# A change to a kernel

A Trainium2 kernel in raw Bass. Each change is traced through the code before it is run; then its result is given, and at the end why.

## The inputs

From the reference program:

~~~python
D_MODEL = 1024
BATCH = 1
SEQ = 256
DEPTH = 2
N_BRANCH = 4
HEAD_DIM = 64
BRANCH_WIDTH = D_MODEL // N_BRANCH
N_HEADS = BRANCH_WIDTH // HEAD_DIM
NORM_EPS = 1e-6
RW_DECAY_LORA = 64
RW_AAA_LORA = 64
RW_GATE_LORA = 128
RW_DECAY_SCALE = 0.606531
RW_LN_EPS = 64e-5
SB_BLOCK = 128
RET_CHUNK = 128
RET_GN_EPS = 1e-5
ROPE_BASE = 10000.0
CONV_WIDTH = 31
CONV_LN_EPS = 1e-5
D_FF = 2816
N_EXPERTS = 8
TOP_K = 2
D_FF_EXPERT = 1408
MOE_BLOCK = 256
RW_IN = 3 * BRANCH_WIDTH + RW_DECAY_LORA + RW_AAA_LORA + RW_GATE_LORA
SB_IN = 3 * BRANCH_WIDTH
RET_IN = 4 * BRANCH_WIDTH
CONV_IN = 2 * BRANCH_WIDTH
N_IN = RW_IN + SB_IN + RET_IN + CONV_IN
MIX_SPLITS = [RW_IN, RW_IN + SB_IN, RW_IN + SB_IN + RET_IN]
RW_SPLITS = [BRANCH_WIDTH, 2 * BRANCH_WIDTH, 3 * BRANCH_WIDTH,
             3 * BRANCH_WIDTH + RW_DECAY_LORA, 3 * BRANCH_WIDTH + RW_DECAY_LORA + RW_AAA_LORA]
DEPTH_2 = 1
N_HEADS_2 = 8
N_KV_GROUPS = 2
GROUP_SIZE = N_HEADS_2 // N_KV_GROUPS
CMP_STRIDE = 16
def setup_inputs(seed=0):
    out = dict(first_inputs(seed))
    for name, value in second_inputs(seed + 1).items():
        if name != "x":
            out[name + "_2"] = value
    return out
def setup_inputs(seed=0):
    import zlib
    import numpy as np
    out = dict(_drawn_inputs(seed))
    spreads = {}
    factors = {'rw_w2': 3.013,
     'rw_k_k': 15.136,
     'rw_ln_b': 8.0,
     'sb_q_norm': 3.072,
     'sb_k_norm': 2.737,
     'conv_b': 7.087,
     'conv_ln_b': 8.0,
     'q_norm_gain_2': 8.0,
     'k_norm_gain_2': 8.0,
     'cmp_b1_2': 8.0,
     'lru_ba_2': 64.0,
     'lru_bx_2': 45.236,
     'rel_bias_2': 5.845}
    for name, (base, spread) in spreads.items():
        noise = np.random.default_rng([zlib.crc32(name.encode()), seed]).standard_normal(out[name].shape)
        drawn = base * np.exp(spread * noise) if base else spread * noise
        out[name] = __import__('jax').numpy.asarray(drawn.astype(out[name].dtype))
    for name, factor in factors.items():
        out[name] = (out[name] * factor).astype(out[name].dtype)
    return out
~~~

## The kernel

This version passes the check below. Parts that the changes do not touch are left out, as marked.

~~~python
import concourse.bass as bass
import numpy as np
from concourse import mybir
F32 = mybir.dt.float32
U32 = mybir.dt.uint32
I32 = mybir.dt.int32
F32R = mybir.dt.float32r
ALU = mybir.AluOpType
ACT = mybir.ActivationFunctionType
AX = mybir.AxisListType
P = 128
T = 256
TT2 = T // P
D = 1024
KD = D // P
# ... lines 16 to 45 left out
PCOL = {}
_at = 0
for _name, _n in [("norm_mix", 8), ("norm_ffn", 8), ("mu", 8), ("w0", 2), ("a0", 2), ("k_k", 2), ("k_a", 2),
# ... lines 49 to 55 left out
QCOL = {}
_at = 0
for _name, _n in [("gain", 8), ("q_gain", 1), ("k_gain", 3), ("b1", 4), ("pe", 32), ("w2", 256), ("conv_w", 16),
# ... lines 59 to 65 left out
for _name, _n in [("ident", 128), ("ones", 128), ("eps", 8), ("iota8", 8), ("flip", 128), ("headones", 128), ("swap", 128), ("cos", 256), ("sin", 256),
# ... lines 67 to 72 left out
def constants():
# ... lines 74 to 80 left out
    put("ones", np.ones((P, P), np.float32))
# ... lines 82 to 99 left out
    put("negones", -np.ones((P, P), np.float32))
    same = i[:, None] // CH == i[None, :] // CH
    before = (same & (i[:, None] < i[None, :])).astype(np.float32)
    upto = (same & (i[:, None] <= i[None, :])).astype(np.float32)
# ... lines 104 to 114 left out
        self.sem = {e: nc.alloc_semaphore(f"{e}_steps") for e in ("pe", "act", "dve", "pool", "sp")}
# ... lines 116 to 119 left out
    def done(self, engine, name=None, by=1):
        self.count[engine] += by
        if name:
            assert (self.section, name) not in self.steps, name
            self.steps[self.section, name] = (engine, self.count[engine])
        return self.sem[engine], by
    def after(self, name, section=None):
        engine, n = self.known[section or self.section, name] if self.known is not None else ("pe", 1)
        return self.sem[engine], n
def program(nc, dram, known):
    plan = Plan(nc, known)
    after, done = plan.after, plan.done
# ... lines 132 to 138 left out
    x = sb("x_chan", KD, T).rearrange("p (k t) -> p k t", k=KD)
# ... lines 140 to 149 left out
    banks = {n: nc.alloc_psum_tensor(f"bank_{n}", [P, 512], F32)[:, :] for n in ("P0", "P1", "Z0", "Z1", "O", "C", "Y", "X")}
# ... lines 151 to 153 left out
    C = lambda name, i=0, n=None: col(cst, CCOL, name, i, n)
    eps = lambda name: C("eps", EPS_COL[name], 1)
    ident = C("ident")
    env = dict(nc=nc, plan=plan, after=after, done=done, blk_in=blk_in, blk_used=blk_used, ring=ring, cst=cst, x=x, params=params, router_gain=router_gain, token_rms=token_rms,
               ring_lo=ring_lo, w_hi=w_hi, h_hi=h_hi, h_lo=h_lo, wt=wt, parts=parts, arena=arena, arena_at=arena_at, banks=banks, C=C, eps=eps, ident=ident, dram=dram, col=col)
    loop_sems = {}
    def sem(name, section=None):
# ... lines 161 to 164 left out
    env.update(sem=sem)
    routing, experts = gathered_sections(env)
    run_sections(env, load=load_section(env), mix0=mix_section(env, 0), dense=dense_section(env),
# ... lines 168 to 170 left out
        run_sections(env, overflow=overflow_section(env))
        nc.all_engine_barrier()
    run_sections(env, moe=experts, second=second_section(env))
# ... lines 174 to 213 left out
    pe.matmul(out, hi, x_hi, start=start, stop=False, skip_group_check=True)
    pe.matmul(out, hi, x_lo, start=False, stop=False, skip_group_check=True)
    return pe.matmul(out, lo, x_hi, start=False, stop=stop, skip_group_check=True)
# ... lines 217 to 222 left out
    def __init__(self, env, pe, first, slots=None):
        self.env, self.pe, self.first, self.n, self.unreleased, self.splits = env, pe, first, 0, 0, 0
# ... lines 225 to 236 left out
        self.pe.wait_ge(self.env["sem"]("blocks_lo_parts_written"), self.splits)
# ... lines 238 to 257 left out
    def __init__(self, env, a, first, blocks, section=None, slots=None, raw=0):
        self.raw = raw
        self.slots = slots or env["w_hi"]
        self.env, self.a, self.first, self.blocks, self.n = env, a, first, blocks, 0
        self.done = env["sem"]("blocks_hi_parts_written", section)
    def upto(self, count):
        env, a = self.env, self.a
        for i in range(self.n, min(count - self.raw, len(self.blocks))):
            n = self.first + self.blocks[i]
            slot = n % RING
            a.wait_ge(env["blk_in"][slot], (n // RING + 1) * 16)
            if i >= len(self.slots):
                a.wait_ge(env["blk_used"], self.first + self.blocks[i - len(self.slots)] + 1)
            elif self.first:
                a.wait_ge(env["blk_used"], self.first)
            a.activation(self.slots[i % len(self.slots)], env["ring"][:, slot, :], ACT.Copy)\
             .then_inc(self.done, 1)
            self.n = i + 1
class LoParts:
    def __init__(self, env, v, first, blocks, section=None, slots=None, raw=0):
        self.raw = raw
        self.slots = slots or env["w_hi"]
        self.env, self.v, self.first, self.blocks, self.n = env, v, first, blocks, 0
        self.hi_done = env["sem"]("blocks_hi_parts_written", section)
        self.done = env["sem"]("blocks_lo_parts_written", section)
    def upto(self, count):
        env, v = self.env, self.v
        for i in range(self.n, min(count - self.raw, len(self.blocks))):
            slot = (self.first + self.blocks[i]) % RING
            v.wait_ge(self.hi_done, i + 1)
            v.tensor_tensor(env["ring_lo"][:, slot, :], env["ring"][:, slot, :], self.slots[i % len(self.slots)].bitcast(F32),
                            ALU.subtract).then_inc(self.done, 1)
            self.n = i + 1
RAW = 4
MIX_SPLIT = [n for n in range(RAW, 74) if n not in (42, 43, 44, 45, 60, 61, 64, 65)]
SEC_SPLIT = [*range(RAW, 11), 15, 16, 21, 22, *range(23, 47), *range(55, 63)]
def load_section(env):
    nc, dram, x, ring, banks = env["nc"], env["dram"], env["x"], env["ring"], env["banks"]
    after, done, ident, C = env["after"], env["done"], env["ident"], env["C"]
# ... lines 297 to 300 left out
    def sync(sp):
        sp.dma_start(xin, dram["x"].rearrange("o (a p) d -> p (o a) d", p=P)).then_inc(env["sem"]("x_in"), 16)
        sp.dma_start(env["cst"][:, 0:early], dram["consts"][:, 0:early]).then_inc(env["sem"]("early_constants_in"), 16)
        for l in range(LAYERS):
            sp.dma_start(env["params"][:, l, :], dram["params"][l][:, 0:PMAIN]).then_inc(env["sem"](f"params_{l}_in"), 16)
# ... lines 306 to 309 left out
        pe.wait_ge(env["sem"]("early_constants_in"), 16)
        pe.wait_ge(env["sem"]("x_in"), 16)
# ... lines 312 to 322 left out
def mix_section(env, layer):
    nc, dram, x, banks, h_hi, h_lo = (env[n] for n in ("nc", "dram", "x", "banks", "h_hi", "h_lo"))
    after, done, C, eps, ident, col, plan = (env[n] for n in ("after", "done", "C", "eps", "ident", "col", "plan"))
    first = MIX1_AT if layer else 0
    P0, P1, Z0, Z1, BO, BC, BY, BX = (banks[n] for n in ("P0", "P1", "Z0", "Z1", "O", "C", "Y", "X"))
# ... lines 328 to 330 left out
    prm = env["params"][:, layer]
    R = lambda name, i=0, n=1: col(prm, PCOL, name, i, n)
# ... lines 333 to 349 left out
    sig, av, cumL, eP, eN, eM, kk = (cut(2, T) for _ in range(7))
# ... lines 351 to 357 left out
    rg, acc, scr = (cut(2, T) for _ in range(3))
# ... lines 359 to 369 left out
    S = rflat[:, 0:256].rearrange("p (a j n) -> p a j n", a=2, j=2)
# ... lines 371 to 374 left out
    sqx = merged
    xg = gates[:, 0]
    sqx2 = gates[:, 0]
    if layer == 0:
        env.update(dense_squares=sqx2, dense_xg=gates[:, 1], dense_rms=az[:, 0:T])
    flat = lambda a: a.rearrange("p j t -> p (j t)")
    def sync(sp):
        if layer:
            sp.wait_ge(*after("h2_lo_3", "mix0"))
        sp.dma_start(lora, dram["params"][layer][:, PMAIN:PN]).then_inc(env["sem"]("lora_weights_in"), 16)
        load_blocks(env, sp, first if layer else 3, first + MIX_BLOCKS)
    def gpsimd(g):
        if layer:
            g.wait_ge(*after("h2_lo_3", "mix0"))
        g.memset(praw[:, :, 0:1], 0.0).then_inc(*done("pool", "praw_zeroed"))
        if layer == 0:
# ... lines 391 to 393 left out
    def tensor(pe):
        blocks = Blocks(env, pe, first)
        def project(bank, j, name=None):
            if blocks.n < RAW:
                return blocks.unsplit(bank[:, j * T:(j + 1) * T], xg, None if blocks.n else square_sum)
            hi, lo = blocks.split()
            for k in range(KD):
                if blocks.n == RAW + 1 and k % 2 == 0:
# ... lines 402 to 408 left out
        def project_values():
            for b in range(4):
                hi, lo = blocks.split(2)
                for i in range(2):
                    k = 2 * b + i
                    for a in range(TT2):
                        s = slice(a * P, (a + 1) * P)
                        mm = three_passes(pe, (P0, P1)[a], h_hi[:, k, s], h_lo[:, k, s], hi[:, i, :], lo[:, i, :],
                                          k == 0, k == KD - 1)
                        if (i, a) == (0, 0):
                            blocks.release(mm)
                        if k == KD - 1:
# ... lines 421 to 431 stand in the diff
        def take(bank, reader):
            if bank.tensor.name in readers:
                pe.wait_ge(*after(readers[bank.tensor.name]))
            readers[bank.tensor.name] = reader
        turn = [0]
        def in_proj(name):
            bank = bank_of[turn[0] % 2]
            turn[0] += 1
            take(bank, name)
            for j in range(2):
                mm = project(bank, j)
            mm.then_inc(*done("pe", "p_" + name))
# ... lines 444 to 448 left out
        pe.wait_ge(env["sem"]("lora_weights_in"), 16)
# ... lines 450 to 458 left out
        take(BX, "kk_norm")
        if layer == 0:
            pe.wait_ge(env["sem"]("late_constants_in", "load"), 16)
        pe.wait_ge(*after("kk_sq"))
        pe.matmul(BX, C("headones"), flat(scr), start=True, stop=True).then_inc(*done("pe", "kk_ss"))
# ... lines 464 to 475 left out
        pe.matmul(BC, C("headones"), flat(scr), start=True, stop=True).then_inc(*done("pe", "rkr_sum"))
# ... lines 477 to 482 left out
        take(BX, "sbq_rms")
        pe.wait_ge(*after("sbq_sq"))
        pe.matmul(BX, C("headones"), flat(sbo), start=True, stop=True).then_inc(*done("pe", "sbq_ss"))
        in_proj("conv_a")
        take(BX, "sbk_rms")
        pe.wait_ge(*after("sbk_sq"))
        pe.matmul(BX, C("headones"), flat(sbo), start=True, stop=True).then_inc(*done("pe", "sbk_ss"))
# ... lines 490 to 521 left out
        def gram(c):
# ... lines 523 to 529 left out
            if c % 4 == 0:
                take(BX, f"A_{c // 4}")
            for j in range(2):
                mm = pe.matmul(quad(BX)[:, c % 4, :], KR[:, j, c, 0, :], BK[:, 0, j, c, :], start=(j == 0), stop=(j == 1))
# ... lines 534 to 547 left out
        def squares(g, k):
# ... lines 549 to 557 left out
            if k < 4:
                take(BX, f"MT_{g}_{k}")
                for i in range(4):
                    mm = pe.matmul(quad(BX)[:, i, :], m[i], mt[i], start=True, stop=True)
# ... lines 562 to 606 left out
        pe.matmul(Z1, C("headones"), flat(scr), start=True, stop=True).then_inc(*done("pe", "ret_ss"))
# ... lines 608 to 612 left out
        for j in range(2):
            mm = pe.matmul(Z0[:, 0:T], C("ones"), acc[:, j, :], start=(j == 0), stop=(j == 1))
# ... lines 615 to 619 left out
        for j in range(2):
            mm = pe.matmul(Z1[:, 0:T], C("ones"), scr[:, j, :], start=(j == 0), stop=(j == 1))
# ... lines 622 to 731 left out
                blocks.unreleased += 1
            mm.then_inc(*done("pe", f"p_x_{q}"))
        env[f"mix{layer}_blocks"] = blocks
    def scalar(a):
        def link(ins, name=None):
            ins.then_inc(*done("act", name))
            a.wait_ge(plan.sem["act"], plan.count["act"])
        def act(out, in_, func, name=None, **kw):
            link(a.activation(out, in_, func, **kw), name)
        hi = HiParts(env, a, first, MIX_SPLIT, raw=RAW)
        if layer == 0:
            a.wait_ge(env["sem"]("early_constants_in", "load"), 16)
# ... lines 744 to 754 stand in the diff
        hi.upto(RAW + 2)
        def h_part(name, src):
            for q in range(4):
                a.wait_ge(*after(f"{src}_{q}"))
                act(h_hi[:, 2 * q:2 * q + 2, :], merged[:, 2 * q:2 * q + 2, :], ACT.Copy, f"{name}_{q}")
        h_part("h_hi", "h")
        hi.upto(RAW + 3)
        for q in range(2, 4):
# ... lines 763 to 777 stand in the diff
        a.wait_ge(*after("w0h"))
        a.wait_ge(*after("lora_w"))
        for j in range(2):
            act(sig[:, j, :], Z0[:, j * T:(j + 1) * T], ACT.Tanh, "thw" if j else None, scale=0.5, bias=w0h[:, j:j + 1])
        a.wait_ge(*after("lora_a"))
        for j in range(2):
            act(av[:, j, :], Z1[:, j * T:(j + 1) * T], ACT.Tanh, "tha" if j else None, scale=0.5,
                bias=w0h[:, 2 + j:3 + j])
        a.wait_ge(*after("kk_ss"))
        act(kn, pair(BX), ACT.Sqrt, "kk_norm")
        hi.upto(15)
        a.wait_ge(*after("cum"))
        act(eP, cumL, ACT.Exp, scale=-RW_SCALE)
        act(eN, cumL, ACT.Exp, scale=RW_SCALE)
        act(eM, prev, ACT.Exp, "decays", scale=-RW_SCALE)
# ... lines 793 to 802 left out
        act(acc, rg, ACT.Tanh, "rg_th", scale=0.5)
        a.wait_ge(*after("sbq_ss"))
        act(sbqn, pair(BX), ACT.Sqrt, "sbq_rms", bias=eps("sbq"))
        act(sbo, sbk, ACT.Square, "sbk_sq")
# ... lines 807 to 810 left out
        act(sbkn, pair(BX), ACT.Sqrt, "sbk_rms", scale=1.0 / HD, bias=eps("norm"))
# ... lines 812 to 814 left out
        act(acc, pair(P0), ACT.Tanh, "conv_b", scale=0.5)
        def gate(q):
# ... lines 817 to 820 left out
            act(gates[:, slot, d:d + 2, :], pair((P1, P0)[gturn(q) % 2]), ACT.Tanh, f"gate_{q}", scale=0.5)
# ... lines 822 to 849 left out
        act(scr, rkk, ACT.Square, "ret_sq")
# ... lines 851 to 853 left out
        act(rq, pair(Z1), ACT.Sqrt, "ret_std", scale=1.0 / HD, bias=eps("gn"))
# ... lines 855 to 858 left out
        act(scr, acc, ACT.Square, "conv_sq")
        m_copy(1, 4)
        a.wait_ge(*after("conv_ss"))
        act(at_[:, 0:T], Z1[:, 0:T], ACT.Sqrt, "conv_std", scale=1.0 / T, bias=eps("gn"))
        a.wait_ge(*after("conv_lin"))
        act(scr, acc, ACT.Tanh, "conv_th", scale=0.5)
        for c in range(NCH):
            hh = c // 2
            if c % 2 == 0:
# ... lines 868 to 870 left out
                act(exz, exz, ACT.Exp, scale=-1.0)
# ... lines 872 to 886 left out
        act(small[:, 8:16], small[:, 0:8], ACT.Sqrt, "y_std", scale=1.0 / HD, bias=eps("rwln"))
# ... lines 888 to 892 left out
        if layer:
            hi.upto(68)
            return
        act(small[:, 16:17], C("ones", 0, 1), ACT.Sqrt)
        for q in range(4):
            hi.upto(62 + 2 * q)
            a.wait_ge(*after(f"x_{q}"))
            act(sqx2[:, 2 * q:2 * q + 2, :], x[:, 2 * q:2 * q + 2, :], ACT.Square, f"sqx2_{q}")
            for k in (2 * q, 2 * q + 1):
                act(gates[:, 1, k, :], x[:, k, :], ACT.Identity, f"xg2_{q}" if k % 2 else None, scale=R("norm_ffn", k))
        if layer == 0:
            env["dense_hi_parts"] = HiParts(env, a, DENSE_AT, range(RAW, DENSE_PARTS * EXP_BLOCKS), "dense", raw=RAW)
            env["dense_hi_parts"].upto(RAW + 1)
        a.wait_ge(*after("ssx2", "dense"))
        act(az[:, 0:T], Z1[:, 0:T], ACT.Sqrt, "x2_rms", scale=1.0 / D, bias=eps("norm"))
        h_part("h2_hi", "h2")
    def vector(v):
# ... lines 910 to 917 left out
        MUL, ADD, SUB, MAX = ALU.mult, ALU.add, ALU.subtract, ALU.max
        lo = LoParts(env, v, first, MIX_SPLIT, raw=RAW)
        def h_part(name, hi_name, q):
            v.wait_ge(*after(f"{hi_name}_{q}"))
            k = slice(2 * q, 2 * q + 2)
            tt(h_lo[:, k, :], merged[:, k, :], h_hi[:, k, :].bitcast(F32), SUB, f"{name}_{q}")
        def normed(gain, name, between=None):
            link(v.reciprocal(az[:, 0:T], az[:, 0:T]), name + "_rms")
            for k in range(KD):
                stt(merged[:, k, :], x[:, k, :], R(gain, k), az[:, 0:T], MUL, MUL, f"{name}_{k // 2}" if k % 2 else None)
                if k == 5 and between:
                    between()
                if k % 2 and k > 1:
                    h_part(name + "_lo", name + "_hi", k // 2 - 1)
            h_part(name + "_lo", name + "_hi", 3)
        def scaled_raw(q):
# ... lines 934 to 945 stand in the diff
            lo.upto(2 * q + 4)
            v.wait_ge(*after(f"rw_raw{q}"))
            tt(scr, praw[:, 2 * q:2 * q + 2, 0:T], praw[:, 2 * q:2 * q + 2, 1:T + 1], SUB)
# ... lines 949 to 955 stand in the diff
        v.wait_ge(*after("lora_g_th"))
        ts(pm[:, 5, :], pm[:, 5, :], 0.5, 0.5, MUL, ADD, name="lora_g_in")
        lo.upto(14)
        v.wait_ge(*after("thw"))
        ts(sig, sig, 0.5, 0.5, MUL, ADD)
        if layer == 0:
            v.wait_ge(env["sem"]("late_constants_in", "load"), 16)
        for j in range(2):
            link(v.tensor_tensor_scan(cumL[:, j, :], C("resets"), sig[:, j, :], 0.0, MUL, ADD))
        tt(prev, cumL, sig, SUB, "cum")
        v.wait_ge(*after("tha"))
        ts(av, av, 0.5, 0.5, MUL, ADD)
        for j in range(2):
            ts(kp[:, j, :], av[:, j, :], 1.0, R("k_a", j), SUB, MUL)
        stt(kp, kp, 1.0, pm[:, 2:4, :], ADD, MUL)
        v.wait_ge(*after("kk_norm"))
        for j in range(2):
            stt(scr[:, j, :], pm[:, j, :], R("r_k", j), kp[:, j, :], MUL, MUL, "rkr" if j else None)
# ... lines 974 to 976 left out
        tt(kk, kk, kn, MUL)
# ... lines 978 to 983 left out
        for hh in range(4):
            lo.upto(18 + hh)
            j, b, c0 = hh // 2, (hh % 2) * HD, hh * CH
            tt(KR[b:b + HD, j, :, 0, c0:c0 + CH], chunks(kk, j, b), chunks(eM, j, b), MUL)
            tt(KR[b:b + HD, j, :, 1, c0:c0 + CH], chunks(pm, j, b), chunks(eP, j, b), MUL)
            tt(BK[b:b + HD, 0, j, :, c0:c0 + CH], chunks(kk, j, b), chunks(av, j, b), MUL)
# ... lines 990 to 1004 left out
        def sb_norm(name, i):
# ... lines 1006 to 1010 left out
            else:
                stt(raw, raw, R("sb_q" if name == "sbq" else "sb_k"), rms, MUL, MUL, f"{name}_n")
        lo.upto(26)
        cos, sin = (C(n).unsqueeze(1).broadcast_to([P, 2, T]) for n in ("cos", "sin"))
        for raw, out, bank, swap, name in ((rq, rqr, BO, "swap_q", "rot_q"), (rkk, rkr, BC, "swap_k", "rot_k")):
            tt(out, raw, cos, MUL)
            v.wait_ge(*after(swap))
            tt(scr, pair(bank), sin, MUL, name)
            tt(out, out, scr, ADD, name + "_in")
# ... lines 1020 to 1022 left out
        def taps(first, last):
            for k in range(first, last):
                for j in range(2):
                    w = R("dw", j * TAPS + k)
# ... lines 1027 to 1030 left out
        for c in range(NCH):
# ... lines 1032 to 1034 left out
            if c % 4 == 3:
# ... lines 1036 to 1038 left out
                tt(A, quad(BX), C("negstrict").unsqueeze(1).broadcast_to([P, 4, P]), MUL, f"A_{g}")
# ... lines 1040 to 1044 left out
        def mt_copy(g, k):
            v.wait_ge(*after(f"p_MT_{g}_{k}"))
            link(v.tensor_copy(MT[:, k % 2], quad(BX)), f"MT_{g}_{k}")
# ... lines 1048 to 1059 left out
        def apply(branch, slot, banks2, pairs=range(4)):
            for q in pairs:
# ... lines 1062 to 1068 left out
                else:
                    stt(scr, gt, 1.0, bank, ADD, MUL, f"applied_{branch}_{q}")
                    tt(out, out, scr, ADD, f"merged_{q}" if last else None)
# ... lines 1072 to 1090 left out
        for j in range(2):
            ts(acc[:, j, :], acc[:, j, :], 0.5, R("conv_b", j), MUL, ADD, name="conv_y" if j else None)
# ... lines 1093 to 1102 left out
        for j in range(2):
            stt(rkk[:, j, :], rkk[:, j, :], R("ret_gn", j), rq[:, j, :], MUL, MUL)
# ... lines 1105 to 1115 left out
        for j in range(2):
            stt(acc[:, j, :], acc[:, j, :], R("conv_ln_w", j), at_[:, 0:T], MUL, MUL)
        for j in range(2):
            ts(acc[:, j, :], acc[:, j, :], R("conv_ln_b", j), None, ADD, name="conv_lin" if j else None)
# ... lines 1120 to 1123 left out
        ts(scr, scr, 0.5, 0.5, MUL, ADD)
        tt(acc, acc, scr, MUL, "conv_out")
# ... lines 1126 to 1174 left out
        for j in range(2):
            ts(yT[:, j, :], yT[:, j, :], R("rw_ln_w", j), R("rw_ln_b", j), MUL, ADD)
# ... lines 1177 to 1180 left out
        if layer:
            tt(env["router_gain"], R("router", 0, 64).rearrange("p (k e) -> p k e", k=KD),
               R("norm_ffn", 0, 8).unsqueeze(2).broadcast_to([P, KD, EXPERTS]), MUL, "router_gain")
# ... lines 1184 to 1188 left out
        if layer:
            return
        if layer == 0:
            env["dense_lo_parts"] = LoParts(env, v, DENSE_AT, range(RAW, DENSE_PARTS * EXP_BLOCKS), "dense", raw=RAW)
            env["dense_lo_parts"].upto(RAW + 1)
# ... lines 1194 to 1196 left out
def expert_order():
    order = []
    for g in range(GROUPS):
        order.append(("group", g))
        order += {1: [("down", 0), ("down", 1)], 2: [("down", 2), ("down", 3)], 3: [("down", 4), ("down", 5)],
                  5: [("down", f) for f in range(6, FF_TILES)]}.get(g, [])
# ... lines 1203 to 1205 left out
def gathered_sections(env):
    x, wt, parts, banks, rg, rt = (env[n] for n in ("x", "wt", "parts", "banks", "router_gain", "token_rms"))
    after, done, C, eps, ident, col, plan = (env[n] for n in ("after", "done", "C", "eps", "ident", "col", "plan"))
    P0, P1, Z0, Z1, BO, BC, BY, BX = (banks[n] for n in ("P0", "P1", "Z0", "Z1", "O", "C", "Y", "X"))
# ... lines 1210 to 1213 left out
    gain = lambda k: col(env["params"][:, 1], PCOL, "norm_ffn", k, 1)
    cut = carver(env)
    xg = cut(KD, T)
# ... lines 1217 to 1239 left out
    tm_bank = lambda a, half: (BO, BC, BY, BX)[2 * a + half]
    gather_banks = (P0, P1, Z0, Z1, BO, BC, BY, BX)
    BLOCK_LEAD = 3
    def routing_sync(sp):
        sp.wait_ge(*after("x_3", "dense"))
# ... lines 1245 to 1250 left out
          .then_inc(env["sem"]("vec_stored"), 16)
        sp.wait_ge(*after("parts"))
    def routing_gpsimd(g):
        g.wait_ge(*after("x_3", "mix1"))
        for k in range(KD):
            g.tensor_scalar(xg[:, k, :], x[:, k, :], gain(k), None, ALU.mult).then_inc(*done("pool", f"xg_{k}"))
        g.memset(vec[0:8, :, VEC:VEC + 1], 0.0).then_inc(*done("pool", "vec_end"))
        g.wait_ge(*after("parts"))
    def routing_tensor(pe):
# ... lines 1260 to 1281 left out
        pe.wait_ge(env["sem"]("params2_in"), 16)
# ... lines 1283 to 1288 left out
        pe.matmul(Z0[:, 8:16], C("ones"), chosen[:, 0, :], start=True, stop=False)
        pe.matmul(Z0[:, 8:16], C("strictT"), chosen[:, 1, :], start=False, stop=True)
        pe.matmul(Z0[:, 16:24], C("ones"), chosen[:, 0, :], start=True, stop=False)
        pe.matmul(Z0[:, 16:24], C("ones"), chosen[:, 1, :], start=False, stop=True).then_inc(*done("pe", "ranks"))
        pe.wait_ge(*after("parts"))
    def routing_scalar(a):
        for half in range(2):
            a.wait_ge(*after(f"p_xT_{half}"))
            for t in range(TT2):
                a.activation(squares, tm_bank(t, half), ACT.Square, accum_out=ss[:, half, t:t + 1])\
# ... lines 1299 to 1301 left out
        a.activation(rt, ss[:, 0, :], ACT.Sqrt, scale=1.0 / D, bias=eps("norm")).then_inc(*done("act", "token_root"))
        a.wait_ge(*after("token_rms"))
        for half in range(2):
            for t in range(TT2):
                a.activation(htm[0][:, t, half * 512:(half + 1) * 512], tm_bank(t, half), ACT.Identity, scale=rt[:, t:t + 1])\
# ... lines 1307 to 1322 left out
        MUL, ADD, SUB, MAX = ALU.mult, ALU.add, ALU.subtract, ALU.max
# ... lines 1324 to 1374 left out
    def tensor(pe):
# ... lines 1376 to 1405 left out
        def down(e, f):
            hi, lo = blocks.split(2)
            pe.wait_ge(*after(f"hidT_lo_{e}_{f // 2}"))
            for half, bank in enumerate((BY, BX)):
# ... lines 1410 to 1461 left out
    def scalar(a):
        hi = HiParts(env, a, MOE_AT, range(EXPERTS * EXP_BLOCKS), slots=slots)
        hi.upto(2)
        for n in range(2 * KD):
# ... lines 1466 to 1469 left out
            a.activation(hE[0][:, g * QUAD:(g + 1) * QUAD, k, :],
                         gather_banks[n % 8][:, 0:QUAD * CAP].rearrange("p (e s) -> p e s", e=QUAD), ACT.Identity, scale=gain(k))\
             .then_inc(*done("act", f"hE_hi_{n}"))
        for e in range(EXPERTS):
# ... lines 1474 to 1487 left out
            for half, bank in enumerate((BY, BX)):
                a.activation(ysb[0:CAP, half * 512:(half + 1) * 512], bank[0:CAP, :], ACT.Copy)\
                 .then_inc(*(done("act", f"y_{e}") if half else done("act")))
        env["second_hi_parts"] = HiParts(env, a, SEC_AT, SEC_SPLIT, "second", raw=RAW)
        env["second_hi_parts"].upto(RAW + 2)
    def vector(v):
# ... lines 1494 to 1501 left out
        MUL, ADD, SUB, MAX = ALU.mult, ALU.add, ALU.subtract, ALU.max
        lo = LoParts(env, v, MOE_AT, range(EXPERTS * EXP_BLOCKS), slots=slots)
        lo.upto(1)
        for n in range(2 * KD):
# ... lines 1506 to 1509 left out
            v.scalar_tensor_tensor(out=hE[1][:, g * QUAD:(g + 1) * QUAD, k, :],
                                   in0=gather_banks[n % 8][:, 0:QUAD * CAP].rearrange("p (e s) -> p e s", e=QUAD), scalar=gain(k),
# ... lines 1512 to 1536 left out
        env["second_lo_parts"] = LoParts(env, v, SEC_AT, SEC_SPLIT, "second", raw=RAW)
        env["second_lo_parts"].upto(RAW + 2)
# ... lines 1539 to 1544 left out
def dense_section(env):
    x, banks, h_hi, h_lo = (env[n] for n in ("x", "banks", "h_hi", "h_lo"))
    after, done, ident, plan = (env[n] for n in ("after", "done", "ident", "plan"))
    hid_banks = [banks[n] for n in ("Z0", "P1", "P0")]
    squares, xg, rms = (env[n] for n in ("dense_squares", "dense_xg", "dense_rms"))
# ... lines 1550 to 1557 left out
    def tensor(pe):
        blocks = Blocks(env, pe, DENSE_AT)
        def square_sum(q):
            pe.wait_ge(*after(f"sqx2_{q}", "mix0"))
            for k in (2 * q, 2 * q + 1):
                mm = pe.matmul(banks["Z1"][:, 0:T], env["C"]("ones"), squares[:, k, :], start=(k == 0), stop=(k == KD - 1))
# ... lines 1564 to 1568 left out
        def up(f):
# ... lines 1570 to 1572 left out
            if f == 2:
                pe.wait_ge(*after("x_3", "mix0"))
            if f >= 3:
                pe.wait_ge(*after(f"hid_{f - 3}"))
            for i in range(2):
                if blocks.n < RAW:
                    mm = blocks.unsplit(bank[:, i * T:(i + 1) * T], xg, None if blocks.n else square_sum)
                    continue
                hi, lo = blocks.split()
                for k in range(KD):
                    if blocks.n == RAW + 1 and k % 2 == 0:
# ... lines 1584 to 1611 left out
    def scalar(a):
        hi = env["dense_hi_parts"]
        hi.upto(RAW + 2)
# ... lines 1615 to 1623 left out
    def vector(v):
        lo = env["dense_lo_parts"]
        lo.upto(RAW + 2)
# ... lines 1627 to 1650 left out
def overflow_section(env):
    nc, x, wt, banks, ident, rt = (env[n] for n in ("nc", "x", "wt", "banks", "ident", "token_rms"))
    SLOTS = 3
    sem = lambda name: env["sem"](name, "overflow")
    out_banks = [banks[n] for n in ("O", "C", "Y", "X")]
    up_banks, Z0, Z1 = (banks["P0"], banks["P1"]), banks["Z0"], banks["Z1"]
# ... lines 1657 to 1713 left out
    def scalar(a):
        with a.Fori(0, EXPERTS) as e:
            for g in range(GROUPS):
                a.wait_ge(groups_in, a.snap(e * GROUPS + (g + 1)))
                for t in range(TT2):
                    a.activation(sl[:, t, 0:wide(g)], up_banks[t][:, 0:wide(g)], ACT.Silu, scale=rt[:, t:t + 1]).then_inc(gated, 1)
# ... lines 1720 to 1742 left out
def second_section(env):
    nc, dram, x, banks, h_hi, h_lo = (env[n] for n in ("nc", "dram", "x", "banks", "h_hi", "h_lo"))
    after, done, C, eps, ident, col, plan = (env[n] for n in ("after", "done", "C", "eps", "ident", "col", "plan"))
    P0, P1, Z0, Z1, BO, BC, BY, BX = (banks[n] for n in ("P0", "P1", "Z0", "Z1", "O", "C", "Y", "X"))
# ... lines 1747 to 1751 left out
    R = lambda name, i=0, n=1: col(prm, QCOL, name, i, n)
    sqx = cut(KD, T)
    rms = cut(T)
    q = cut(4, T)
    kk = cut(2, T)
# ... lines 1757 to 1784 left out
    lrec = sqx[:, 0:4]
# ... lines 1786 to 1788 left out
    xg = bass.AP(uc.tensor, uc.offset, [uc.ap[0], [T, KD], [1, T]])
# ... lines 1790 to 1793 left out
    def sync(sp):
        sp.wait_ge(env["sem"]("vec_stored", "routing"), 16)
        sp.wait_ge(*after("x_3", "moe"))
# ... lines 1797 to 1805 left out
            sp.dma_start(dram["out"].rearrange("o (a p) d -> a p (o d)", p=P)[a], ysb[:, a, :])\
              .then_inc(*done("sp", "stored", by=16) if a else done("sp", by=16))
        sp.wait_ge(*after("stored"))
    def gpsimd(g):
        g.wait_ge(*after("x_3", "moe"))
        g.memset(up[:, :, 0:3], 0.0).then_inc(*done("pool", "zeroed"))
    def tensor(pe):
        blocks = Blocks(env, pe, first)
        turn, readers = [0], {}
        def take(bank, reader):
            if bank.tensor.name in readers:
                pe.wait_ge(*after(readers[bank.tensor.name]))
# ... lines 1818 to 1828 stand in the diff
                return blocks.unsplit(bank[:, j * T:(j + 1) * T], xg, None if blocks.n else square_sum)
            hi, lo = blocks.split()
            for k in range(KD):
                if waits and k % 2 == 0:
                    pe.wait_ge(*after(f"{waits}_{k // 2}"))
                mm = three_passes(pe, bank[:, j * T:(j + 1) * T], hi[:, k, :], lo[:, k, :], h_hi[:, k, :], h_lo[:, k, :],
                                  k == 0, k == KD - 1)
                if k == 0:
                    blocks.release(mm)
            blocks.unreleased += 1
            return mm
        def values(bank):
# ... lines 1841 to 1866 left out
        for j, (src, name) in enumerate(((0, "q0"), (1, "q1"))):
            take((Z0, Z1)[j], f"{name}_rms")
            pe.wait_ge(*after(f"{name}_sq"))
            pe.matmul((Z0, Z1)[j], C("headones"), sqx[:, 2 * j:2 * j + 2, :].rearrange("p j t -> p (j t)"), start=True,
                      stop=True).then_inc(*done("pe", f"{name}_ss"))
        take(BX, "k_rms")
        pe.wait_ge(*after("k_sq"))
        pe.matmul(BX, C("headones"), sqx[:, 4:6, :].rearrange("p j t -> p (j t)"), start=True, stop=True)\
# ... lines 1875 to 1896 left out
        w2 = R("w2", 0, 256).rearrange("p (i u d) -> p i u d", i=2, u=2)
# ... lines 1898 to 1926 left out
        for b in range(2):
            take((BY, BX)[b], f"csc_{b}")
            for i in range(8):
                j, a = i // 2, i % 2
                mm = pe.matmul((BY, BX)[b][:, i * NC:(i + 1) * NC], q[b * HD:(b + 1) * HD, j, a * P:(a + 1) * P],
# ... lines 1932 to 1934 left out
        wa, wx = (R(n, 0, 512).rearrange("p (j n) -> p j n", j=4) for n in ("wa", "wx"))
# ... lines 1936 to 1946 left out
        for b in range(4):
            bank = (BC, BO, BY, BX)[b]
# ... lines 1949 to 1952 left out
        def scores(n):
# ... lines 1954 to 1957 left out
            pe.matmul(bank[:, 0:P], q[b * HD:(b + 1) * HD, j, 0:P], kk[b * HD:(b + 1) * HD, br_, 0:P], start=True,
                      stop=False, skip_group_check=True)
            pe.matmul(bank[:, P:P + T], q[b * HD:(b + 1) * HD, j, P:T], kk[b * HD:(b + 1) * HD, br_, :], start=False,
# ... lines 1961 to 1971 left out
        def gather(n):
            hn, br_ = n // 2, n % 2
            j, b = hn // 2, hn % 2
            bank = (BO, BX)[j // 2]
# ... lines 1976 to 2025 left out
        for a in range(TT2):
            for g in range(2):
                bank = (Z0, Z1)[g]
                take(bank, f"yh_{a}_{g}")
                pe.wait_ge(*after("x_3"))
                for i in range(4):
                    mm = pe.transpose(bank[:, i * P:(i + 1) * P], x[:, 4 * g + i, a * P:(a + 1) * P], ident)
                mm.then_inc(*done("pe", f"p_y_{a}_{g}"))
    def scalar(a):
        def link(ins, name=None):
            ins.then_inc(*done("act", name))
            a.wait_ge(plan.sem["act"], plan.count["act"])
        def act(out, in_, func, name=None, **kw):
            link(a.activation(out, in_, func, **kw), name)
# ... lines 2040 to 2048 stand in the diff
        hi.upto(RAW + 3)
        def h_part(name, src_name, src):
            for i in range(4):
                a.wait_ge(*after(f"{src_name}_{i}"))
                act(h_hi[:, 2 * i:2 * i + 2, :], src[:, 2 * i:2 * i + 2, :], ACT.Copy, f"{name}_{i}")
        h_part("h_hi", "h", hn)
        hi.upto(6)
        a.wait_ge(*after("q0"))
        act(sqx[:, 0:2, :], q[:, 0:2, :], ACT.Square, "q0_sq")
        hi.upto(8)
        a.wait_ge(*after("p_q1"))
        act(q[:, 2:4, :], pair(P0), ACT.Copy, "q1")
        act(sqx[:, 2:4, :], q[:, 2:4, :], ACT.Square, "q1_sq")
        hi.upto(10)
        a.wait_ge(*after("p_k"))
        act(kk, pair(P1), ACT.Copy, "k_raw")
        act(sqx[:, 4:6, :], kk, ACT.Square, "k_sq")
# ... lines 2066 to 2075 left out
        act(mg[:, 0:2, :], pair(BX), ACT.Sqrt, "k_rms", scale=1.0 / HD, bias=eps("norm"))
        a.wait_ge(*after("p_brT"))
        act(brg.rearrange("p a n -> p (a n)"), BY[:, T:T + 48], ACT.Sigmoid, "brg")
        for i, name in enumerate(("k", "v")):
            hi.upto(13 + 2 * i)
            a.wait_ge(*after(f"p_hid_{name}"))
            for half in range(2):
                act(hid[:, i, half].rearrange("p g c -> p (g c)"), (BC, BO)[i][:, half * 2 * NC:(half + 1) * 2 * NC],
                    ACT.Silu, f"hid_{name}" if half else None, bias=R("b1", 2 * i + half))
# ... lines 2085 to 2089 left out
        act(krms[:, 0:NC], kc[:, 0:NC], ACT.Square, "kc_sq")
# ... lines 2091 to 2097 left out
        act(krms[:, 16:16 + NC], BY[:, 0:NC], ACT.Sqrt, "kc_rms", scale=1.0 / HD, bias=eps("norm"))
# ... lines 2099 to 2102 left out
        act(sp8[:, 4:8], sp8[:, 0:4], ACT.Exp, "lam_exp", scale=-1.0)
# ... lines 2104 to 2108 left out
        for n, out, bias in (("r", ru, "ba"), ("i", iu, "bx")):
            for half in range(2):
                a.wait_ge(*after(f"p_lru_{n}{half}"))
                for j in range(2):
                    act(out[:, 2 * half + j, :], (Z0, Z1)[half][:, j * T:(j + 1) * T], ACT.Sigmoid,
                        f"lru_{n}{half}" if j else None, bias=R(bias, 2 * half + j))
# ... lines 2115 to 2118 left out
        for j in range(4):
            act(ru[:, j, :], ru[:, j, :], ACT.Tanh, "lru_th" if j == 3 else None, scale=sp8[:, 36 + j:37 + j])
        act(tmp, ru, ACT.Sqrt, "lru_sqrt", scale=-1.0)
        for n in range(16):
# ... lines 2123 to 2137 left out
            if n % 2:
# ... lines 2139 to 2142 left out
                act(out, pair((P1, P0)[i % 2]), ACT.Tanh, f"mg_{i}", scale=0.5)
# ... lines 2144 to 2146 left out
        h_part("m_hi", "merged", sqx)
        hi.upto(47)
    def vector(v):
        def link(ins, name=None):
            ins.then_inc(*done("dve", name))
            v.wait_ge(plan.sem["dve"], plan.count["dve"])
        tt = lambda out, a0, a1, op, name=None: link(v.tensor_tensor(out, a0, a1, op), name)
        ts = lambda out, a0, s1, s2, op0, op1=None, name=None: link(
            v.tensor_scalar(out, a0, s1, s2, op0) if op1 is None else v.tensor_scalar(out, a0, s1, s2, op0, op1), name)
        stt = lambda out, a0, s, a1, op0, op1, name=None: link(
            v.scalar_tensor_tensor(out=out, in0=a0, scalar=s, in1=a1, op0=op0, op1=op1), name)
        MUL, ADD, SUB, MAX = ALU.mult, ALU.add, ALU.subtract, ALU.max
        lo = env["second_lo_parts"]
        def h_part(name, hi_name, src, i):
# ... lines 2161 to 2166 stand in the diff
            stt(hn[:, k, :], x[:, k, :], R("gain", k), rms, MUL, MUL, f"h_{k // 2}" if k % 2 else None)
            if k % 2 and k > 1:
                h_part("h_lo", "h_hi", hn, k // 2 - 1)
        h_part("h_lo", "h_hi", hn, 3)
        lam = R("lambda", 0, 4)
        stt(sp8[:, 0:4], lam, -1.0, lam, MUL, MAX, name="lam_abs")
        def spread(i, name):
            for g in range(2):
                for par in range(2):
                    tt(kv2[par * HD:(par + 1) * HD, g, 0:T - par], P0[g * HD:(g + 1) * HD, i * T + par:(i + 1) * T],
                       rms[g * HD:(g + 1) * HD, par:T], MUL)
            link_pe = R("pe", 16 * i, 16).unsqueeze(2).broadcast_to([P, 16, NC])
# ... lines 2179 to 2187 left out
        lo.upto(RAW + 3)
# ... lines 2189 to 2191 left out
        for j in range(2):
# ... lines 2193 to 2195 left out
            stt(q[:, 2 * j:2 * j + 2, :], q[:, 2 * j:2 * j + 2, :], R("q_gain"), s, MUL, MUL, f"q{j}_n")
        v.wait_ge(*after("k_rms"))
        link(v.reciprocal(mg[:, 0:2, :], mg[:, 0:2, :]))
        for i in range(2):
            stt(kk[:, i, :], kk[:, i, :], R("k_gain", 1 + i), mg[:, i, :], MUL, MUL, "k_n" if i else None)
        v.wait_ge(*after("p_hid_k"))
        lo.upto(15)
        for g in range(2):
            tok = bass.AP(kvv.tensor, kvv[:, g, 0:1].offset, [kvv.ap[0], [2, 16], [16, NC]])
            tt(blk[:, :, g, :], tok, R("pe", 16, 16).unsqueeze(2).broadcast_to([P, 16, NC]), ADD, "blk_v" if g else None)
# ... lines 2206 to 2208 left out
        stt(kc[:, 0:NC], kc[:, 0:NC], R("k_gain", 0), krms[:, 16:16 + NC], MUL, MUL, "kc")
# ... lines 2210 to 2223 left out
        for half in range(2):
            lo.upto(21 if half else 20)
            v.wait_ge(*after(f"u{half}"))
            for j in (2 * half, 2 * half + 1):
                ts(uc[:, j, :], up[:, j, 0:T], R("conv_w", 4 * j), R("conv_b", j), MUL, ADD)
                for k in range(1, 4):
                    stt(uc[:, j, :], up[:, j, k:k + T], R("conv_w", 4 * j + k), uc[:, j, :], MUL, ADD,
# ... lines 2231 to 2237 left out
        for b in range(2):
            v.wait_ge(*after(f"p_csc_{b}"))
            tt(sc[:, 8 * b:8 * b + 8, :], (BY, BX)[b][:, 0:8 * NC].rearrange("p (i c) -> p i c", i=8),
# ... lines 2241 to 2249 left out
        for a_ in range(2):
            s = sc.rearrange("p (h a) c -> p a h c", a=2)[:, a_]
            tt(s, s, R("cmp_ok", 16 * a_, NC).unsqueeze(1).broadcast_to([P, 8, NC]), MUL, "cprob" if a_ else None)
# ... lines 2253 to 2270 left out
        for b in range(4):
            v.wait_ge(*after(f"p_pcT_{b}"))
            link(v.tensor_copy(pcT[0:NC, 2 * b:2 * b + 2, :].rearrange("p h t -> p (h t)"), (BC, BO, BY, BX)[b][0:NC, :]),
# ... lines 2274 to 2297 left out
        for i in range(2):
            v.wait_ge(*after("p_o_15" if i else "p_o_7"))
            tt(o[:, 2 * i:2 * i + 2, :], gn[:, 2 * i:2 * i + 2, :], pair((BO, BX)[i]), MUL, f"o_{i}")
        for name, gate in (("yb", mg), ("ya", mga)):
            for i in range(4):
# ... lines 2303 to 2305 left out
                out = sqx[:, 2 * i:2 * i + 2, :]
                if name == "yb":
                    stt(out, g2, 1.0, bank, ADD, MUL, f"yb_{i}")
                else:
                    stt(tmp[:, 0:2, :], g2, 1.0, bank, ADD, MUL, f"ya_{i}")
                    tt(out, out, tmp[:, 0:2, :], ADD, f"merged_{i}")
                    if i:
                        h_part("m_lo", "m_hi", sqx, i - 1)
        h_part("m_lo", "m_hi", sqx, 3)
# ... lines 2315 to 2334 left out
def lay_out(i):
# ... lines 2336 to 2373 left out
    for l in range(LAYERS):
# ... lines 2375 to 2377 left out
        put("norm_mix", _chans(i["norm_mix"][l], 8))
# ... lines 2379 to 2395 left out
    put2("gain", _chans(i["norm_gain_2"], 8))
# ... lines 2397 to 2410 left out
    put2("rel", np.concatenate([i["rel_bias_2"], np.ones((1, HEADS2), np.float32)], 0))
# ... lines 2412 to 2441 left out
~~~

## The check

Each version is built for the chip and then run in the instruction-level simulator with its race detector on. The run must end, and the outputs must be finite and agree with the reference within bounds. A version can fail by a data race, a semaphore race, a deadlock, NaN or inf, wrong values, a read of memory that it has not written, or a refusal by the build. The simulator fills memory that was never written with NaN and refuses most reads of bytes that still belong to an earlier tile. The race detector takes semaphore waits and drains, with what follows from them, as order. Queue order serves between TensorE's matmuls and transposes, except in the row-tile case below; on another engine it does not order a compute instruction's write after an earlier compute instruction's read, whatever the distance. It also counts as data races, when nothing orders them, two engines on one PSUM bank and 32-partition quadrant, reads included; two matmuls from different row tiles of one tiling mode into one bank and quadrant; and two Pool instructions in which different Q7 cores both read or both write the same 16 partitions, the cores being counted from each operand's start partition. A wait on an engine's compute instruction covers its earlier compute instructions. Most reads of SBUF or PSUM bytes last written under another tensor's name are refused, padding included.

## Change 1, to the kernel above

~~~diff
--- before.py
+++ after.py
@@ -421,11 +421,12 @@
                             mm.then_inc(*done("pe", f"p_values_{a}"))
                 blocks.unreleased += 1
         def square_sum(q):
-            pe.wait_ge(*after(f"sqx_{q}"))
-            for k in (2 * q, 2 * q + 1):
-                mm = pe.matmul(Z1[:, 0:T], C("ones"), sqx[:, k, :], start=(k == 0), stop=(k == KD - 1))
-            if q == 3:
-                mm.then_inc(*done("pe", "ssx"))
+            for p in ([q], [0], [1, 2, 3], [], [])[1 + q if layer else 0]:
+                pe.wait_ge(*after(f"sqx_{p}"))
+                for k in (2 * p, 2 * p + 1):
+                    mm = pe.matmul(Z1[:, 0:T], C("ones"), sqx[:, k, :], start=(k == 0), stop=(k == KD - 1))
+                if p == 3:
+                    mm.then_inc(*done("pe", "ssx"))
             pe.wait_ge(*after(f"xg_{q}"))
         bank_of = [P0, P1]
         readers = {Z1.tensor.name: "x_rms"}
@@ -744,11 +745,12 @@
         act(small[:, 16:17], C("ones", 0, 1), ACT.Sqrt)
         for q in range(4):
             a.wait_ge(*(after(f"x_{q}", "dense") if layer else after(f"x_{2 * q + 1}", "load")))
-            act(sqx[:, 2 * q:2 * q + 2, :], x[:, 2 * q:2 * q + 2, :], ACT.Square, f"sqx_{q}")
+            a.activation(sqx[:, 2 * q:2 * q + 2, :], x[:, 2 * q:2 * q + 2, :], ACT.Square).then_inc(*done("act", f"sqx_{q}"))
             if q == 0:
                 a.wait_ge(env["sem"](f"params_{layer}_in", "load"), 16)
-            for k in (2 * q, 2 * q + 1):
-                act(xg[:, k, :], x[:, k, :], ACT.Identity, f"xg_{q}" if k % 2 else None, scale=R("norm_mix", k))
+            if q == 0 or layer == 0:
+                for k in (2 * q, 2 * q + 1):
+                    a.activation(xg[:, k, :], x[:, k, :], ACT.Identity, scale=R("norm_mix", k))                     .then_inc(*done("act", f"xg_{q}" if k % 2 else None))
         hi.upto(RAW + 1)
         a.wait_ge(*after("ssx"))
         act(az[:, 0:T], Z1[:, 0:T], ACT.Sqrt, "x_rms", scale=1.0 / D, bias=eps("norm"))
@@ -763,15 +765,16 @@
             hi.upto(2 * q + 4)
             a.wait_ge(*after(f"p_rw_raw{q}"))
             act(praw[:, 2 * q:2 * q + 2, 1:T + 1], pair((P0, P1)[q % 2]), ACT.Copy, f"rw_raw{q}")
-        hi.upto(10)
-        a.wait_ge(*after("kkr"))
-        act(scr, kk, ACT.Square, "kk_sq")
         hi.upto(12)
         a.wait_ge(*after("p_sbq_raw"))
         act(sbq, pair(P0), ACT.Copy, "sbq_raw")
         act(sbo, sbq, ACT.Square, "sbq_sq")
+        a.wait_ge(*after("mixed"))
         act(pm[0:64, 4, :], pm[0:64, 4, :], ACT.Tanh, "lora_w_in")
         act(pm[:, 5, :], pm[:, 5, :], ACT.Tanh, "lora_g_th", scale=0.5)
+        hi.upto(13)
+        a.wait_ge(*after("kkr"))
+        act(scr, kk, ACT.Square, "kk_sq")
         hi.upto(14)
         a.wait_ge(*after("p_sbk_raw"))
         act(sbk, pair(P1), ACT.Copy, "sbk_raw")
@@ -934,12 +937,17 @@
             v.wait_ge(*after(f"p_rw_raw{q}"))
             tt(praw[:, 2 * q:2 * q + 2, 1:T + 1], pair((P0, P1)[q]), az[:, 0:T].unsqueeze(1).broadcast_to([P, 2, T]), MUL,
                f"rw_raw{q}")
+        v.wait_ge(env["sem"](f"params_{layer}_in", "load"), 16)
+        if layer:
+            v.wait_ge(*after("x_3", "dense"))
+            for k in range(2, KD):
+                v.tensor_scalar(xg[:, k, :], x[:, k, :], R("norm_mix", k), None, MUL)                 .then_inc(*done("dve", f"xg_{k // 2}" if k % 2 else None))
         lo.upto(RAW + 1)
-        v.wait_ge(env["sem"](f"params_{layer}_in", "load"), 16)
         v.wait_ge(*after("x_rms"))
         normed("norm_mix", "h", lambda: scaled_raw(0))
         lo.upto(RAW + 2)
         scaled_raw(1)
+        lo.upto(RAW + 4)
         ts(w0h, R("w0", 0, 4), 0.5, None, MUL, name="w0h")
         v.wait_ge(*after("praw_zeroed"))
         for q in range(4):
@@ -949,7 +957,7 @@
             for j in range(2):
                 out = vv[:, j, :] if q == 2 else pm[:, 2 * q + j - (2 if q == 3 else 0), :]
                 stt(out, scr[:, j, :], R("mu", 2 * q + j), praw[:, 2 * q + j, 1:T + 1], MUL, ADD,
-                    "v" if q == 2 and j else None)
+                    {(2, 1): "v", (3, 1): "mixed"}.get((q, j)))
         for j in range(2):
             ts(kk[:, j, :], pm[:, 2 + j, :], R("k_k", j), None, MUL, name="kkr" if j else None)
         lo.upto(12)
@@ -1818,11 +1826,12 @@
             readers[bank.tensor.name] = reader
         take(BX, "x_rms")
         def square_sum(q):
-            pe.wait_ge(*after(f"sqx_{q}"))
-            for k in (2 * q, 2 * q + 1):
-                mm = pe.matmul(BX[:, 0:T], C("ones"), sqx[:, k, :], start=(k == 0), stop=(k == KD - 1))
-            if q == 3:
-                mm.then_inc(*done("pe", "ssx"))
+            for p in ([0], [1, 2, 3], [], [])[q]:
+                pe.wait_ge(*after(f"sqx_{p}"))
+                for k in (2 * p, 2 * p + 1):
+                    mm = pe.matmul(BX[:, 0:T], C("ones"), sqx[:, k, :], start=(k == 0), stop=(k == KD - 1))
+                if p == 3:
+                    mm.then_inc(*done("pe", "ssx"))
             pe.wait_ge(*after(f"xg_{q}"))
         def tile(bank, j, waits=None):
             if blocks.n < RAW:
@@ -2040,9 +2049,10 @@
         hi = env["second_hi_parts"]
         for i in range(4):
             a.wait_ge(*after(f"x_{i}", "moe"))
-            act(sqx[:, 2 * i:2 * i + 2, :], x[:, 2 * i:2 * i + 2, :], ACT.Square, f"sqx_{i}")
-            for k in (2 * i, 2 * i + 1):
-                act(xg[:, k, :], x[:, k, :], ACT.Identity, f"xg_{i}" if k % 2 else None, scale=R("gain", k))
+            a.activation(sqx[:, 2 * i:2 * i + 2, :], x[:, 2 * i:2 * i + 2, :], ACT.Square).then_inc(*done("act", f"sqx_{i}"))
+            if i == 0:
+                for k in (0, 1):
+                    a.activation(xg[:, k, :], x[:, k, :], ACT.Identity, scale=R("gain", k)).then_inc(*done("act", "xg_0" if k else None))
         act(table_ready, C("ones", 0, 1), ACT.Sqrt)
         a.wait_ge(*after("ssx"))
         act(rms, BX[:, 0:T], ACT.Sqrt, "x_rms", scale=1.0 / D, bias=eps("norm"))
@@ -2161,6 +2171,9 @@
             v.wait_ge(*after(f"{hi_name}_{i}"))
             k = slice(2 * i, 2 * i + 2)
             tt(h_lo[:, k, :], src[:, k, :], h_hi[:, k, :].bitcast(F32), SUB, f"{name}_{i}")
+        v.wait_ge(*after("x_3", "moe"))
+        for k in range(2, KD):
+            v.tensor_scalar(xg[:, k, :], x[:, k, :], R("gain", k), None, MUL).then_inc(*done("dve", f"xg_{k // 2}" if k % 2 else None))
         v.wait_ge(*after("x_rms"))
         link(v.reciprocal(rms, rms))
         for k in range(KD):
~~~

### Trace

1. Hunks in order.
- Mix `square_sum`: groups `sqx` matmuls by layer, in bank Z1.
- Mix scalar start: drops the links on `sqx`/`xg`; in layer 1 ACT writes only `xg_0`.
- Mix scalar: `kk_sq` moves below `lora_g_th`; adds `mixed` and `hi.upto(13)`.
- Mix vector: moves the params wait up, writes `xg` k=2..7 in layer 1, adds `lo.upto(RAW + 4)`.
- Names `mixed` at (q, j) = (3, 1).
- Second `square_sum`: groups in bank BX.
- Second scalar: no links, only `xg_0`.
- Second vector: writes `xg` k=2..7.

2. Mix `square_sum` index. In layer 0 the index is 0, so the list is [q], as before. In layer 1, q=0 gives [0]; q=1 gives [1, 2, 3]; q=2 and q=3 give []. The k values are 0,1, then 2..7: start at k=0, stop at k=7, `ssx` once. The loop name `p` does not touch `P`. Z1 receives each k once, and the interleaved xg matmuls use another bank, so no accumulation group loses its bits.

3. Does grouping create a cycle in layer 1? At q=1 PE waits `sqx_3` (ACT, after `x_3` of dense), then `xg_1` (DVE). DVE reaches xg_1 after params and `x_3` of dense, both before any wait on `x_rms`. ACT writes sqx_0..3 without waiting for PE. `hi.upto(RAW + 1)` can wait for `blk_used` at `first`, which belongs to earlier sections' blocks. No edge returns.

4. Unlinked ACT writes. `a.activation(sqx...)` and `a.activation(xg...)` write separate ranges, `merged` and `gates[:, 0]`, and read `x` and params, none written by a neighbour in this group. Each increments the act semaphore, so the counts stay those of `plan.count`. PE reads wait on `sqx_p` and `xg_q`. The next linked act waits for the whole count. A dropped self-wait would matter only for a dependent pair, and there is none here.

5. DVE write of `xg` in layer 1: are its earlier users finished? `gates[:, 0]` was `sqx2` in mix0, read by PE for dense `ssx2`. Dense `x_3` follows dense's last down products on PE, so a wait on it covers PE's earlier reads. The wait also closes DVE's own writes of `x` against the unlinked `tensor_scalar` reads. ACT's old writes there are ordered through PE's reads. `norm_mix` is covered by the moved `params_{layer}_in` wait. k=2..7 names xg_1, xg_2, xg_3 at odd k, and ACT names xg_0; each name is registered once.

6. The DVE ops are [P, T] with a [P, 1] scalar, one tensor input, SBUF output: legal. The following `lo.upto` writes `ring_lo`, which is apart, and the next `link` waits for the full dve count.

7. Added `lo.upto(RAW + 4)` covers blocks 4..7 in order. Could ACT fail to provide hi 7? ACT after `h_hi_3` does upto(7), then for q=2 `hi.upto(8)`. Its h inputs come from `normed`, which DVE has finished. If there are few slots, say two, block 7's hi waits for block 5's use. Release comes with a later block's first matmul, namely block 6's. That needs lo 6, which DVE writes before waiting for hi 7, and bank P1, whose reader `rw_raw1` is `scaled_raw(1)`, placed before the new line. So even the tight case moves. The later `lo.upto(8)` at q=2 becomes empty.

8. `mixed`: for q=3 the output index is 6+j-2, so pm 4 and pm 5. Name (3, 1) is the last of the pair and the link covers (3, 0). ACT's Tanh on pm[0:64, 4] and pm[:, 5] waits for it, replacing what `kkr` gave. DVE's concurrent `kk` ops read pm 2 and 3 only. `(2, 1)` still names `v`.

9. Late `kk_sq`: who touches `scr` and `kk` meanwhile? It waits `kkr`, after DVE's last `scr` read in the q loop. After `lora_g_th` DVE writes only pm 5 and lo parts before it waits `thw`; `thw` follows `kk_sq` on ACT. The next DVE write of `scr` follows `kk_norm`, which follows `kk_ss`. Closed.

10. Removed early `kkr` wait: `sbq` and `sbo` are now written after only `p_sbq_raw`, possibly beside DVE's q=3 ops on `praw`, `scr`, `pm` and `kk`. The allocations of `sbq` and `sbo` are left out, so an alias with praw is neither shown nor excluded. By name they are separate from all of these.

11. `hi.upto(13)` before `kk_sq`: it needs block 12 loaded and, depending on slot count, an earlier block used. With two slots that is block 10, released by block 11's first matmul; its lo comes from DVE `lo.upto(12)`, placed before the `lora_g_th` wait. PE's `kk_sq` wait stands below the `lora_weights_in` line; the placement of the sbk projection is left out, but nothing printed puts it after that wait. `lora_w_in` and `lora_g_th` precede this point on ACT, so the inputs of the LoRA matmuls are not held by it.

12. Second section. q=0 gives [0], q=1 gives [1, 2, 3], then empty; `ssx` is registered once. DVE waits `x_3` of moe, then writes k=2..7 of the `uc` view before `x_rms`. ACT waits `ssx`, PE waits `sqx_3` and then xg_1, and DVE needs neither: no cycle. The `gain` read: PE waited `params2_in` in routing before `ranks`, and moe's `x_3` on DVE stands behind later PE results, so the load is ordered. Earlier arena readers on PE end before `x_3`. Later DVE writes of `uc` follow `u0`/`u1`, long after PE read xg.

13. Arithmetic is the same product on another engine, with ordinary rounding. The riskiest new access is DVE's `xg` write in layer 1 over the dense squares' bytes, closed by `v.wait_ge(*after("x_3", "dense"))`. The residue is the unseen allocation of `sbq`/`sbo` and the PE order around `kk_sq`. The printed lines forecast a pass.

Verdict before the run: it passes the check (chance of passing: 83 in 100).

### Result

The version passed the check. It also gave the right result on a Trainium2 chip.

## Why change 1 passed

A near version failed with a data race:

~~~text
RaceCondition: Single-core race (core 0)
READ(x_chan) without proper synchronization with prior op WRITE(x_chan) which is DVE instruction #533, but this READ is only synchronized with DVE instructions through #531.
Prior Instruction I-9091 : DVE TensorTensor wait:S[pe_steps]>=211 out=[dt.float32@x_chan_set+512:[[2048, 128], [1, 512]]] in=[dt.float32@x_chan_set+512:[[2048, 128], [1, 512]], dt.float32@bank_C_set:[[512, 128], [1, 512]]] op=AluOpType.add  update:S[dve_steps]++1
[cut]
~~~

From that version to this one:

~~~diff
--- before.py
+++ after.py
@@ -766,13 +766,14 @@
             a.wait_ge(*after(f"p_rw_raw{q}"))
             act(praw[:, 2 * q:2 * q + 2, 1:T + 1], pair((P0, P1)[q % 2]), ACT.Copy, f"rw_raw{q}")
-        hi.upto(10)
-        a.wait_ge(*after("kkr"))
-        act(scr, kk, ACT.Square, "kk_sq")
         hi.upto(12)
         a.wait_ge(*after("p_sbq_raw"))
         act(sbq, pair(P0), ACT.Copy, "sbq_raw")
         act(sbo, sbq, ACT.Square, "sbq_sq")
+        a.wait_ge(*after("mixed"))
         act(pm[0:64, 4, :], pm[0:64, 4, :], ACT.Tanh, "lora_w_in")
         act(pm[:, 5, :], pm[:, 5, :], ACT.Tanh, "lora_g_th", scale=0.5)
+        hi.upto(13)
+        a.wait_ge(*after("kkr"))
+        act(scr, kk, ACT.Square, "kk_sq")
         hi.upto(14)
         a.wait_ge(*after("p_sbk_raw"))
@@ -939,4 +940,5 @@
         v.wait_ge(env["sem"](f"params_{layer}_in", "load"), 16)
         if layer:
+            v.wait_ge(*after("x_3", "dense"))
             for k in range(2, KD):
                 v.tensor_scalar(xg[:, k, :], x[:, k, :], R("norm_mix", k), None, MUL)                 .then_inc(*done("dve", f"xg_{k // 2}" if k % 2 else None))
@@ -956,5 +958,5 @@
                 out = vv[:, j, :] if q == 2 else pm[:, 2 * q + j - (2 if q == 3 else 0), :]
                 stt(out, scr[:, j, :], R("mu", 2 * q + j), praw[:, 2 * q + j, 1:T + 1], MUL, ADD,
-                    "v" if q == 2 and j else None)
+                    {(2, 1): "v", (3, 1): "mixed"}.get((q, j)))
         for j in range(2):
             ts(kk[:, j, :], pm[:, 2 + j, :], R("k_k", j), None, MUL, name="kkr" if j else None)
@@ -2170,4 +2172,5 @@
             k = slice(2 * i, 2 * i + 2)
             tt(h_lo[:, k, :], src[:, k, :], h_hi[:, k, :].bitcast(F32), SUB, f"{name}_{i}")
+        v.wait_ge(*after("x_3", "moe"))
         for k in range(2, KD):
             v.tensor_scalar(xg[:, k, :], x[:, k, :], R("gain", k), None, MUL).then_inc(*done("dve", f"xg_{k // 2}" if k % 2 else None))
~~~

The easiest break was moving `xg` for k = 2..7 from ACT to DVE. DVE now reads `x[:, k, :]` with `v.tensor_scalar`, while DVE's own residual adds wrote `x` at the end of the preceding section. Issue order on VectorE is no order for a read after a write: the Trainium skill's VectorE page says the DRAIN does not make a same-engine read-after-write safe, and the checker counts only waits and drains there, with what follows from them. The added `v.wait_ge(*after("x_3", "dense"))` and `v.wait_ge(*after("x_3", "moe"))` give DVE that wait on its own last write.

The near version lacks both. Its message names a READ of `x_chan` after DVE instruction #533, a TensorTensor add from `bank_C` into `x_chan`, with the reader synchronized only through #531. That is a residual add whose completion nobody on the reading side awaited. The reader is cut from the message. Of the lines that differ, only the two `x_3` waits order a read of `x`, and they stand directly before the new `tensor_scalar` reads, so the reader is one of those; which of the two sections it stands in is not shown.

The near version also lacks `mixed` and reads `pm` 4 and 5 on ACT with the early `kkr` wait still in place, so that part was ordered there. Once `kk_sq` moved down, `a.wait_ge(*after("mixed"))` had to take over.

The trace in hindsight. The forecast was right. Step 5 decided it: it names the `x_3` wait as what "closes DVE's own writes of `x`" against the unlinked reads. Step 12 cites the moe wait for cycles, the `gain` load and the overwritten bytes, not for this read of `x`. Step 13 ranks the write "over the dense squares' bytes" as riskiest; the near run shows the read of `x` as the access that raced, closed by the same line. Steps 10 and 11 rested on left-out lines (allocation of `sbq`/`sbo`, PE order around `kk_sq`), step 7 on an assumed slot count, and step 12 partly on unseen PE readers; the pass settles these for the checker, and the chip run gave the right result.

To carry over. When work moves to another engine, check whether that engine itself last wrote the inputs, and find the wait, direct or through another engine, or the explicit drain that orders its read after that write; program order on VectorE is not enough.
